# A change to a kernel

A Trainium2 kernel in raw Bass. Each change is traced through the code before it is run; then its result is given, and at the end why.

## The inputs

From the reference program:

~~~python
D_MODEL = 1024
BATCH = 1
SEQ = 256
DEPTH = 2
N_HEADS = 8
N_KV_HEADS = 2
HEAD_DIM = 64
ATTN_WIDTH = N_HEADS * HEAD_DIM
KV_WIDTH = N_KV_HEADS * HEAD_DIM
WINDOW = 128
BLOCK = 128
ROPE_DIM = HEAD_DIM // 4
ROPE_THETA = 500000.0
CONV_WIDTH = D_MODEL - ATTN_WIDTH
CONV_K = 3
MIX_WIDTH = ATTN_WIDTH + CONV_WIDTH
IN_WIDTH = ATTN_WIDTH + 2 * KV_WIDTH + 3 * CONV_WIDTH
SPLITS = (ATTN_WIDTH, ATTN_WIDTH + KV_WIDTH, ATTN_WIDTH + 2 * KV_WIDTH,
          ATTN_WIDTH + 2 * KV_WIDTH + CONV_WIDTH, ATTN_WIDTH + 2 * KV_WIDTH + 2 * CONV_WIDTH)
N_EXPERT_GROUPS = 4
EXPERTS_PER_GROUP = 8
N_EXPERTS = N_EXPERT_GROUPS * EXPERTS_PER_GROUP
TOP_K = 2
D_EXPERT = 512
MOE_BLOCK = 256
EPS = 1e-6
NEG_INF = -1e30
N_MIXERS = 2
D_FF = 2816
POOL_WINDOWS = (2, 4, 8, 16)
N_POOL_GROUPS = 4
POOL_GROUP = D_MODEL // N_POOL_GROUPS
N_HEADS_2 = 16
HEAD_DIM_2 = D_MODEL // N_HEADS_2
N_KV_GROUPS = 4
HEADS_PER_GROUP = N_HEADS_2 // N_KV_GROUPS
ROPE_DIM_2 = HEAD_DIM_2 // 4
def setup_inputs(seed=0):
    out = dict(first_inputs(seed))
    for name, value in second_inputs(seed + 1).items():
        if name != "x":
            out[name + "_2"] = value
    return out
def setup_inputs(seed=0):
    import zlib
    import numpy as np
    out = dict(_drawn_inputs(seed))
    spreads = {}
    factors = {'attn_sink': 8.0,
     'norm_conv_out': 2.841,
     'b_router_group': 18.464,
     'b_router_expert': 14.942,
     'nsa_cmp_pos_k_2': 7.785,
     'norm_attn_out': 3.454,
     'norm_ffn': 3.694}
    for name, (base, spread) in spreads.items():
        noise = np.random.default_rng([zlib.crc32(name.encode()), seed]).standard_normal(out[name].shape)
        drawn = base * np.exp(spread * noise) if base else spread * noise
        out[name] = __import__('jax').numpy.asarray(drawn.astype(out[name].dtype))
    for name, factor in factors.items():
        out[name] = (out[name] * factor).astype(out[name].dtype)
    return out
~~~

## The kernel

This version passes the check below. Parts that the changes do not touch are left out, as marked.

~~~python
from contextlib import ExitStack
import numpy as np
import concourse.bass as bass
from concourse import mybir
F32 = mybir.dt.float32
F32R = mybir.dt.float32r
I32 = mybir.dt.int32
ALU = mybir.AluOpType
ACT = mybir.ActivationFunctionType
AX_X = mybir.AxisListType.X
P = 128
SEQ, D = 256, 1024
TT = SEQ // P
KT = D // P
EPS = 1e-6
DH = 64
SCALE = DH ** -0.5
BIG = 1e30
NE, NG = 32, 4
DE = 512
CAP = 64
PAIRS = NE // 2
MORE = SEQ // CAP - 1
FAR = 1e4
FF = 2816
NCMP = 15
ROPE = 16
THETA = 500000.0
# ... lines 29 to 38 stand in the diff
_at = 0
for _n, _w in (("ident", P), ("upper", P), ("ones", P), ("fold", CAP), ("iota", CAP), ("tie", NG + NE), ("rope_c", TT * ROPE),
# ... lines 41 to 44 left out
def constants():
    c = np.zeros((P, N_CONSTS), np.float32)
    def put(name, a):
        lo, hi = CONSTS[name]
# ... lines 49 to 81 left out
class Follow:
    def __init__(self, step=None):
        self.step, self.n, self.p, self.per = step, {}, None, {}
    def past(self, sem, k=1):
        self.n[sem.name] = (sem, self.n.get(sem.name, (sem, 0))[1] + k)
    def to(self, sem, k=1):
        self.past(sem, k)
        v = self.n[sem.name][1]
        if self.p is not None:
            v = self.p * self.per[sem.name] + (v - self.per[sem.name] * self.first)
        return v
    def after(self, sem, k):
        return self.n.get(sem.name, (sem, 0))[1] + k
    def enter(self, p, per, first=0):
        self.p, self.per, self.first = p, {s.name: k for s, k in per.items()}, first
        self.was = {k: v for k, v in self.n.items()}
    def leave(self, passes):
        got = {k: v[1] - self.was.get(k, (0, 0))[1] for k, v in self.n.items()}
        got = {k: v for k, v in got.items() if v}
        want = {k: v for k, v in self.per.items() if v}
        assert got == want, (got, want)
        for k, v in got.items():
            self.n[k] = (self.n[k][0], self.n[k][1] + v * (passes - 1))
        self.p = None
def build(nc, a, out, stages):
    ctx = ExitStack()
    with ctx:
        def sb(name, shape, dt=F32):
            return ctx.enter_context(nc.sbuf_tensor(name, shape, dt))
        def sem(name):
            return ctx.enter_context(nc.semaphore(name))
        PS = ctx.enter_context(nc.psum_tensor("PS", [P, 8, 512], F32))
        ring = sb("ring", [P, RING, 4096])
        x = sb("x", [P, TT, D])
        hp = sb("hp", [P, TT, D])
# ... lines 117 to 122 stand in the diff
        split = nc.alloc_sbuf_tensor_at("split", [P, SPLIT, 2, HALF], F32R, offset=work_at)
        S_COLS = SPLIT * 2 * HALF
        hid = nc.alloc_sbuf_tensor_at("hid", [P, 4, 2 * CAP], F32R, offset=work_at + 4 * S_COLS)
        H_COLS = 4 * 2 * CAP
        hT_high = nc.alloc_sbuf_tensor_at("hT_high", [P, KT, SEQ], F32R, offset=hT_at)
        hT_low = nc.alloc_sbuf_tensor_at("hT_low", [P, KT, SEQ], F32R, offset=work_at + 4 * S_COLS)
        ffn_hid = nc.alloc_sbuf_tensor_at("ffn_hid", [P, 2, 2, SEQ], F32R,
                                          offset=work_at + 4 * (S_COLS + KT * SEQ))
        xs = nc.alloc_sbuf_tensor_at("xs", [P, 2, KT, 2 * CAP], F32R, offset=hT_at)
        gT = sb("gT", [P, 9, KT])
        cw = sb("cw", [P, 2, 3, 4])
        gaT = sb("gaT", [P, 2, 4])
        gcT = sb("gcT", [P, 2, 4])
# ... lines 136 to 143 stand in the diff
        small = sb("small", [P, 64])
        epsb = sb("epsb", [P, 1])
        flag_f = sb("flag_f", [P, 1])
        flag = sb("flag", [P, 1], I32)
        def const(name, parts=P):
            lo, hi = CONSTS[name]
            return cst[0:parts, lo:hi]
        ident, upper, ones = const("ident"), const("upper"), const("ones")
        ss, root, rstd = small[:, 0:2], small[:, 2:4], small[:, 4:6]
# ... lines 153 to 166 left out
        S = Fields()
        S.set_up = sem("set_up")
        S.const_loaded = sem("const_loaded")
        S.x_loaded = sem("x_loaded")
        S.mix_param_loaded = sem("mix_param_loaded")
        S.param_loaded = sem("param_loaded")
        S.means_loaded = sem("means_loaded")
        S.x_stored = sem("x_stored")
        S.dve_step = sem("dve_step")
        S.act_step = sem("act_step")
        S.x_ready = sem("x_ready")
        S.root_ready = sem("root_ready")
        S.h_ready = sem("h_ready")
        S.hT_psum = sem("hT_psum")
        S.hT_even = sem("hT_even")
        S.hT_odd = sem("hT_odd")
        S.projected = sem("projected")
        S.act_took = sem("act_took")
        S.dve_took = sem("dve_took")
        S.turned_q = sem("turned_q")
        S.q_turned_act = sem("q_turned_act")
        S.q_turned_dve = sem("q_turned_dve")
        S.scored = sem("scored")
        S.masked = sem("masked")
        S.maxed = sem("maxed")
        S.exped = sem("exped")
        S.turned = sem("turned")
        S.turned_taken = sem("turned_taken")
        S.valued = sem("valued")
        S.o_taken = sem("o_taken")
        S.conv_gain = sem("conv_gain")
        S.conv_ss = sem("conv_ss")
        S.conv_root = sem("conv_root")
        S.ya_root = sem("ya_root")
        S.ya_psum = sem("ya_psum")
        S.yaT_ready = sem("yaT_ready")
        S.half_done = sem("half_done")
        S.acc_done = sem("acc_done")
        S.routed = sem("routed")
        S.gate_e = sem("gate_e")
        S.gate_exp = sem("gate_exp")
        S.marked = sem("marked")
        S.ranked = sem("ranked")
        S.flag_ready = sem("flag_ready")
        S.moe_added = sem("moe_added")
        S.ffn_high = sem("ffn_high")
        S.ffn_low = sem("ffn_low")
        S.ffn_used = sem("ffn_used")
        S.ffn_silu = sem("ffn_silu")
        S.ffn_step = sem("ffn_step")
        S.ffn_h = sem("ffn_h")
        S.hT_low = sem("hT_low")
        S.scaled = sem("scaled")
        S.z_built = sem("z_built")
        S.z_pos = sem("z_pos")
        S.hidden = sem("hidden")
        S.hc_ready = sem("hc_ready")
        S.compressed = sem("compressed")
        S.kc_ready = sem("kc_ready")
        S.cscored = sem("cscored")
        S.csub = sem("csub")
        S.cexp = sem("cexp")
        S.p_ready = sem("p_ready")
        S.p_turned = sem("p_turned")
        S.pT_ready = sem("pT_ready")
        S.cvalued = sem("cvalued")
        S.o_first = sem("o_first")
        S.gB_loaded = [sem(f"gB_loaded{i}") for i in range(2)]
        S.loaded = [sem(f"ring_loaded{i}") for i in range(RING)]
        def expert_sems(tag, loaded=None):
# ... lines 237 to 242 stand in the diff
            s.x_made = sem(f"x_made_{tag}")
            s.gu_taken = sem(f"gu_taken_{tag}")
# ... lines 245 to 251 stand in the diff
            s.onehot = sem(f"onehot_{tag}")
            s.onehot_g = sem(f"onehot_g_{tag}")
            s.step = sem(f"step_{tag}")
            s.loaded = loaded or [sem(f"ring_loaded{i}_{tag}") for i in range(RING)]
            return s
        M = expert_sems("moe", S.loaded)
        OV = {l: expert_sems(f"more{l}") for l in range(2) if f"moe{l}" in stages}
# ... lines 259 to 277 left out
        MB = mixer_views()
        def moe_views():
            c = Carve(S_COLS + H_COLS)
            b = Fields()
# ... lines 282 to 289 stand in the diff
            b.posv = c(TT, MORE * NE + 2)
            b.gatev = c(TT, MORE * NE + 2)
# ... lines 292 to 295 left out
            b.oh1, b.oh2, b.mk = c(TT, NE), c(TT, NE), c(TT, NE)
# ... lines 297 to 302 stand in the diff
            b.sF = c(2, SEQ)
            return b
# ... lines 305 to 310 stand in the diff
            b.qnT, b.qrT = c(8, SEQ), c(8, SEQ)
# ... lines 312 to 334 left out
        def z_view(s, g, r, h):
            src = PS[DH * (g % 2):DH * (g % 2 + 1), s, (g // 2) * SEQ:(g // 2 + 1) * SEQ]
            src = src.rearrange("p (n j r) -> p r j n", j=8, r=2)[:, r, :, h:h + NCMP]
# ... lines 338 to 353 left out
        def half_of(first, b, kind):
# ... lines 355 to 358 left out
            src = ring[:, r, 0:KT * width].rearrange("p (k n) -> p k n", k=KT)
            return src[:, :, (b % 2) * BLOCK:(b % 2 + 1) * BLOCK], r
# ... lines 361 to 381 stand in the diff
            def wide(src, lo, hi, used, k):
                load(cols(0, KT, hi - lo), src[:, lo:hi].rearrange("(p k) n -> p k n", k=KT), used, k)
# ... lines 384 to 386 left out
            def expert_src(l, e, which):
                if which == "down":
                    return a["w_expert_down"][l, e].rearrange("(f p) n -> p f n", p=P)
                return a["w_expert_" + which][l, e].rearrange("(p k) n -> p k n", k=KT)
            PAIR = (("gate", 0), ("up", 0), ("gate", 1), ("down", 0), ("up", 1), ("down", 1))
            def pair_loads(l, s, e0, wait, ff):
                for j, (which, e) in enumerate(PAIR):
# ... lines 394 to 413 stand in the diff
                sp.wait_ge(S.flag_ready, w.to(S.flag_ready))
# ... lines 415 to 430 stand in the diff
            def ffn_loads(i, j):
# ... lines 432 to 448 left out
            sp.dma_start(x[:, :, :], a["x"][0].rearrange("(t p) d -> p t d", p=P)).then_inc(S.x_loaded, 16)
# ... lines 450 to 466 left out
        gains = []
        def gain_list():
            g2 = a["norm_gains_2"]
            src = {"moe0": [a["norm_ffn"][0]], "moe1": [a["norm_ffn"][1]], "final": [a["norm_final"]],
# ... lines 471 to 473 left out
        gains = gain_list()
        N_PARAMS = [0, 0]
        @block.gpsimd
        def _(pool):
            w = Follow()
            def par(dst, src, first=False):
                pool.dma_start(dst, src).then_inc(S.mix_param_loaded if first else S.param_loaded, 16)
                N_PARAMS[0 if first else 1] += 16
            with nc.allow_non_contiguous_dma(reason="small parameters, transposed"):
# ... lines 483 to 491 left out
                for l in range(2):
# ... lines 493 to 495 left out
                    par(rbias[:, l, NG:], a["b_router_expert"][l].partition_broadcast(P))
                mixer_params(1)
# ... lines 498 to 504 stand in the diff
                for s, name in enumerate(("nsa_cmp_pos_k_2", "nsa_cmp_pos_v_2")):
# ... lines 506 to 512 stand in the diff
                if i + 1 < len(gains) and st < stages.index("pool") <= gains[i + 1][0] if "pool" in stages else False:
# ... lines 514 to 520 stand in the diff
            n = [0]
# ... lines 522 to 603 left out
            def mixer(l):
# ... lines 605 to 628 left out
                for part in range(2):
# ... lines 630 to 638 left out
                    src = MB.yaT if part else MB.yc
                    wv = view(slot(), 4, D)
                    for t in range(TT):
                        for h in range(2):
                            for c in range(4):
                                last = pe.matmul(PS[:, 4 * part + 2 * t + h, :], src[:, c, t * P:(t + 1) * P],
                                                 wv[:, c, h * 512:(h + 1) * 512], start=(c == 0), stop=(c == 3))
# ... lines 646 to 654 stand in the diff
                            last = pe.matmul(PS[:, 4 + b, (k % 4) * P:(k % 4 + 1) * P],
                                             hp[:, t, k * P:(k + 1) * P], EB.OH[:, t, :],
                                             start=(t == 0), stop=(t == 1))
                    last.then_inc(s.gathered, 1)
# ... lines 659 to 664 stand in the diff
                                last = pe.matmul(PS[:, 4 + m, :], xs[:, e, 4 * h + k, :], wv[:, k, :],
# ... lines 666 to 668 left out
                def turn_sums():
                    for m in range(2):
                        for ft in range(4):
                            lo = (4 * m + ft) * CAP
                            last = pe.matmul(PS[:, 6, lo:lo + CAP], EB.gu[:, m, ft * P:(ft + 1) * P], const("fold"),
                                             start=True, stop=True)
                    last.then_inc(s.gu_turned, 1)
# ... lines 676 to 681 stand in the diff
                                for c in range(2):
                                    last = pe.matmul(PS[:, 6 + c, :], hid[:, 2 * h + k, :],
                                                     wv[:, k, c * 512:(c + 1) * 512],
                                                     start=(h == 0 and k == 0 and part == 0),
# ... lines 686 to 708 stand in the diff
                        for t in range(TT):
# ... lines 710 to 712 left out
                    pe.wait_ge(s.gu_taken, f.to(s.gu_taken, 2))
                    turn_sums()
                    wide_sums(1, 0, 4)
                    pe.wait_ge(s.g_taken, f.to(s.g_taken))
                    pe.wait_ge(s.h_made, f.to(s.h_made))
                    down(6)
                    wide_sums(1, 1, 8)
                    combine(0)
                    pe.wait_ge(s.gu_taken, f.to(s.gu_taken, 2))
# ... lines 722 to 732 stand in the diff
                for t in range(TT):
                    for k in range(KT):
                        last = pe.matmul(PS[:, 4, t * 64:t * 64 + NG + NE], hT[:, k, t * P:(t + 1) * P],
                                         wr[:, l, k, :], start=(k == 0), stop=(k == KT - 1))
                last.then_inc(S.routed, 1)
                pe.wait_ge(S.marked, w.to(S.marked))
                pe.matmul(PS[:, 5, 0:NE], upper, EB.mk[:, 0, :], start=True, stop=True)
                pe.matmul(PS[:, 5, NE:2 * NE], ones, EB.mk[:, 0, :], start=True, stop=False)
                pe.matmul(PS[:, 5, NE:2 * NE], upper, EB.mk[:, 1, :], start=False, stop=True)
# ... lines 742 to 748 stand in the diff
                pe.wait_ge(S.flag_ready, w.to(S.flag_ready))
# ... lines 750 to 756 stand in the diff
                    bank = 4 + 2 * (b % 2) + (kind == "up")
# ... lines 758 to 767 left out
                def down(b):
                    pe.wait_ge(S.ffn_low, w.to(S.ffn_low))
                    pe.wait_ge(S.ffn_h, w.to(S.ffn_h))
                    for ft in range(2):
                        for t in range(TT):
                            for hpart, part in ((0, 0), (0, 1), (1, 0)):
                                wv = split[:, buffer_of(b, "down"), part, :].rearrange("p (k n) -> p k n", k=2)
                                for c in range(2):
                                    last = pe.matmul(PS[:, 2 * t + c, :], ffn_hid[:, hpart, ft, t * P:(t + 1) * P],
                                                     wv[:, ft, c * 512:(c + 1) * 512], start=False, stop=False,
                                                     skip_group_check=True)
# ... lines 779 to 795 left out
                for k in range(LOADS["ffn"]):
# ... lines 797 to 803 stand in the diff
                            pe.wait_ge(S.h_ready, w.to(S.h_ready))
# ... lines 805 to 915 left out
        def _(act):
# ... lines 917 to 919 left out
            def copy(o, i):
                return act.activation(o, i, ACT.Copy)
# ... lines 922 to 972 left out
            def mixer(l):
# ... lines 974 to 993 left out
                copy(MB.kT[:, 0, :], PS[:, 7, 0:SEQ]).then_inc(S.q_turned_act, 1)
# ... lines 995 to 1008 left out
                for c in range(4):
                    if c % 2 == 0:
                        act.wait_ge(S.ya_psum, w.to(S.ya_psum))
# ... lines 1012 to 1018 stand in the diff
                        act.wait_ge(s.loaded[r], f.to(s.loaded[r], 16))
                    copy(split[:, u % SPLIT, 0, :], ring[:, r, (u % 2) * HALF:(u % 2 + 1) * HALF]) \
                        .then_inc(s.high_made, 1)
                def high_x(b):
                    act.wait_ge(s.gathered, f.to(s.gathered))
                    copy(xs[:, :, 4 * b:4 * b + 4, 0:CAP].rearrange("p e k s -> p k e s"),
                         PS[:, 4 + b, :].rearrange("p (k e s) -> p k e s", k=4, e=2)).then_inc(s.x_high, 1)
                def silu():
                    act.wait_ge(s.gu_turned, f.to(s.gu_turned))
                    act.activation(EB.sE.rearrange("p a b -> p (a b)"), PS[:, 6, 0:4 * CAP], ACT.Silu) \
# ... lines 1029 to 1044 stand in the diff
                    take_up()
                    high(6)
                    silu()
                    act.wait_ge(s.half_used, f.to(s.half_used))
                    high(7)
                    act.wait_ge(s.half_used, f.to(s.half_used))
                    high(8)
                    take_gate()
# ... lines 1053 to 1059 stand in the diff
                    act.wait_ge(s.half_used, f.to(s.half_used))
                    take_up()
                    if more:
# ... lines 1063 to 1074 stand in the diff
                    high(u)
                high_x(0)
                high_x(1)
                per = {s.half_used: UNITS, s.gathered: 2, s.gu_turned: 2}
# ... lines 1079 to 1084 left out
            def moe(l):
                norm()
                take_hT(None)
                act.wait_ge(S.gate_e, w.to(S.gate_e))
# ... lines 1089 to 1099 stand in the diff
                counted[0] = first_slot(name)
            def ffn(name):
                norm()
                take_hT(FFN_GAIN[name], hT_high)
                def high(b, kind):
                    src, r = half_of(first_slot(name), b, kind)
# ... lines 1106 to 1220 left out
        def _(v):
# ... lines 1222 to 1322 left out
            def mixer(l):
# ... lines 1324 to 1362 left out
                def finish(i, u, o, fac):
                    v.tensor_tensor(MB.ya[:, u.t, u.g * 256:(u.g + 1) * 256].rearrange("p (r d) -> p r d", r=4),
                                    o, fac.unsqueeze(2).to_broadcast([P, 4, DH]), ALU.mult).then_inc(S.o_taken, 1)
# ... lines 1366 to 1368 left out
                for root_sem, o, i, bank in ((S.conv_root, rstdc, rootc, 0), (S.ya_root, rstd, root, 4)):
# ... lines 1370 to 1372 left out
                    for t in range(TT):
# ... lines 1374 to 1380 stand in the diff
                    for t in range(TT):
                        last = v.tensor_tensor(EB.OH[:, t, :].rearrange("p (e s) -> p e s", e=2), iota,
                                               pos[:, t, bass.ds(e, 2)].unsqueeze(2).to_broadcast([P, 2, CAP]),
                                               ALU.is_equal)
                    last.then_inc(s.onehot, 1)
                    v.wait_ge(s.onehot, f.to(s.onehot))
# ... lines 1387 to 1394 stand in the diff
                    v.tensor_tensor(at[:, :, :, CAP:], PS[:, 4 + b, :].rearrange("p (k e s) -> p k e s", k=4, e=2),
                                    at[:, :, :, 0:CAP], ALU.subtract).then_inc(s.x_made, 1)
                def hidden():
                    v.wait_ge(s.silu_done, f.to(s.silu_done))
                    v.tensor_tensor(EB.sE, PS[:, 6, 4 * CAP:].rearrange("p (k s) -> p k s", k=4), EB.sE, ALU.mult) \
                        .then_inc(s.step, 1)
                    v.wait_ge(s.step, f.to(s.step))
                    v.tensor_copy(hid[:, :, 0:CAP], EB.sE).then_inc(s.step, 1)
                    v.wait_ge(s.step, f.to(s.step))
                    v.tensor_tensor(hid[:, :, CAP:], EB.sE, hid[:, :, 0:CAP], ALU.subtract).then_inc(s.h_made, 1)
                def one_pair(e, more):
                    low(3)
                    for t in range(TT):
                        for part in range(2):
                            last = v.tensor_tensor(EB.OHg[:, t, :, part * CAP:(part + 1) * CAP],
                                                   EB.OH[:, t, :].rearrange("p (e s) -> p e s", e=2),
                                                   gate[:, t, bass.ds(e, 2)].unsqueeze(2).to_broadcast([P, 2, CAP]),
                                                   ALU.mult)
                    last.then_inc(s.onehot_g, 1)
# ... lines 1414 to 1433 stand in the diff
                low(0)
                low(1)
                low(2)
                low_x(0)
# ... lines 1438 to 1444 stand in the diff
                v.wait_ge(s.combined, f.to(s.combined, passes))
# ... lines 1446 to 1448 left out
            def first_best(vals, n, key, best, hot, tie, top):
                v.tensor_reduce(top, vals, AX_X, ALU.max).then_inc(S.dve_step, 1)
# ... lines 1451 to 1453 left out
                v.tensor_tensor(key, key, tie.unsqueeze(1).to_broadcast([P, TT, n]), ALU.mult).then_inc(S.dve_step, 1)
                v.wait_ge(S.dve_step, w.to(S.dve_step))
                v.tensor_reduce(best, key, AX_X, ALU.max).then_inc(S.dve_step, 1)
# ... lines 1457 to 1459 left out
            def moe(l):
                norm(gain=gain_rows())
                take_hT(None)
                B = EB
                tie = const("tie")
                gm, gs, pg, m1, d, e2, m2, g1, g2, best = (B.s[:, i, :] for i in (0, 1, 2, 3, 4, 5, 6, 7, 8, 9))
                def over(ap, n):
# ... lines 1467 to 1497 left out
                v.tensor_tensor(g1, g2, pg, ALU.mult).then_inc(S.dve_step, 1)
                v.wait_ge(S.dve_step, w.to(S.dve_step))
                v.tensor_tensor(g2, g1, e2, ALU.mult).then_inc(S.dve_step, 1)
                v.wait_ge(S.dve_step, w.to(S.dve_step))
                v.memset(B.gate[:, :, NE:NE + 2], 0.0).then_inc(S.dve_step, 1)
                v.wait_ge(S.dve_step, w.to(S.dve_step))
                v.memset(B.pos[:, :, NE:NE + 2], FAR).then_inc(S.dve_step, 1)
                v.wait_ge(S.dve_step, w.to(S.dve_step))
                v.tensor_tensor(B.oh1, B.oh1, over(g1, NE), ALU.mult).then_inc(S.dve_step, 1)
                v.wait_ge(S.dve_step, w.to(S.dve_step))
                v.tensor_tensor(B.oh2, B.oh2, over(g2, NE), ALU.mult).then_inc(S.dve_step, 1)
                v.wait_ge(S.dve_step, w.to(S.dve_step))
                v.tensor_tensor(B.gate[:, :, 0:NE], B.oh1, B.oh2, ALU.add).then_inc(S.dve_step, 1)
                v.wait_ge(S.dve_step, w.to(S.dve_step))
                v.tensor_scalar(B.key, B.mk, -FAR, FAR, ALU.mult, ALU.add).then_inc(S.dve_step, 1)
                v.wait_ge(S.dve_step, w.to(S.dve_step))
                v.wait_ge(S.ranked, w.to(S.ranked))
                v.tensor_tensor(B.pos[:, :, 0:NE], PS[:, 5, 0:2 * NE].rearrange("p (t n) -> p t n", t=TT),
                                B.key, ALU.add).then_inc(S.dve_step, 1)
                v.wait_ge(S.dve_step, w.to(S.dve_step))
                v.tensor_reduce(flag_f[:, :], PS[:, 5, 2 * NE:3 * NE], AX_X, ALU.max).then_inc(S.dve_step, 1)
# ... lines 1519 to 1525 stand in the diff
                with v.If(most > CAP):
                    f = Follow(OV[l].step)
                    v.memset(B.gatev[:, :, MORE * NE:], 0.0).then_inc(f.step, 1)
                    v.wait_ge(f.step, f.to(f.step))
                    v.memset(B.posv[:, :, MORE * NE:], FAR).then_inc(f.step, 1)
                    v.wait_ge(f.step, f.to(f.step))
                    for r in range(MORE):
                        v.tensor_copy(B.gatev[:, :, r * NE:(r + 1) * NE], B.gate[:, :, 0:NE]).then_inc(f.step, 1)
                        v.wait_ge(f.step, f.to(f.step))
# ... lines 1535 to 1541 stand in the diff
            def ffn(name):
# ... lines 1543 to 1545 left out
                v.wait_ge(S.hT_odd, w.after(S.hT_odd, 0))
                v.wait_ge(S.hT_even, w.after(S.hT_odd, 0))
# ... lines 1548 to 1551 left out
                def low(b, kind):
                    src, _ = half_of(first_slot(name), b, kind)
                    v.wait_ge(S.ffn_high, w.to(S.ffn_high))
                    at = split[:, buffer_of(b, kind), :, :].rearrange("p a (k n) -> p a k n", k=KT)
                    v.tensor_tensor(at[:, 1], src, at[:, 0], ALU.subtract).then_inc(S.ffn_low, 1)
# ... lines 1557 to 1737 left out
~~~

## The check

Each version is built for the chip and then run in the instruction-level simulator with its race detector on. The run must end, and the outputs must be finite and agree with the reference within bounds. A version can fail by a data race, a semaphore race, a deadlock, NaN or inf, wrong values, a read of memory that it has not written, or a refusal by the build. The simulator fills memory that was never written with NaN and refuses most reads of bytes that still belong to an earlier tile.

## Change 1, to the kernel above

~~~diff
--- before.py
+++ after.py
@@ -29,10 +29,11 @@
 RING = 6
 HALF = 2048
 SPLIT = 3
+LOW_V = 1280
 UNITS = 2 * RING
 BLOCK = 256
 BLOCKS = FF // BLOCK
-WORK = 15904
+WORK = 16928
 STAGES = ["mix0", "moe0", "mix1", "moe1", "final", "ffn00", "pool", "ffn01", "ffn10", "nsa", "ffn11"]
 LOADS = {"mix": 7, "moe": RING * PAIRS, "fin": 0, "ffn": 18, "poo": 1, "nsa": 10}
 CONSTS = {}
@@ -117,6 +118,7 @@
         hT = sb("hT", [P, KT, SEQ])
         hT_at = nc.sbuf_base - 4 * KT * SEQ
         gB = sb("gB", [P, 2, D])
+        gB_at = nc.sbuf_base - 4 * 2 * D
         cst = sb("cst", [P, N_CONSTS])
         work = sb("work", [P, WORK])
         work_at = nc.sbuf_base - 4 * WORK
@@ -136,8 +138,7 @@
         wr = sb("wr", [P, 2, KT, NG + NE])
         rbias = sb("rbias", [P, 2, NG + NE])
         sink = sb("sink", [P, 2, 8])
-        rows1 = sb("rows1", [33, D])
-        pbias, zeros = rows1[0:1, :], rows1[32:33, 0:512]
+        zeros = sb("zeros", [1, P])[:, :]
         w2k = sb("w2k", [P, 2, 2 * DH])
         w2v = sb("w2v", [P, 2, DH])
         cpos = sb("cpos", [P, 2, 16])
@@ -237,6 +238,7 @@
             s = Fields()
             s.high_made = sem(f"high_made_{tag}")
             s.low_made = sem(f"low_made_{tag}")
+            s.low_rest = sem(f"low_rest_{tag}")
             s.half_used = sem(f"half_used_{tag}")
             s.gathered = sem(f"gathered_{tag}")
             s.x_high = sem(f"x_high_{tag}")
@@ -245,7 +247,8 @@
             s.gu_turned = sem(f"gu_turned_{tag}")
             s.silu_done = sem(f"silu_done_{tag}")
             s.h_made = sem(f"h_made_{tag}")
-            s.y_taken = sem(f"y_taken_{tag}")
+            s.y_high = sem(f"y_high_{tag}")
+            s.y_made = sem(f"y_made_{tag}")
             s.oh_turned = sem(f"oh_turned_{tag}")
             s.g_taken = sem(f"g_taken_{tag}")
             s.combined = sem(f"combined_{tag}")
@@ -282,8 +285,10 @@
             top = c.at
             b.gu = c(2, DE)
             b.sE = c(4, CAP)
-            b.G = c(2, SEQ)
+            b.gs = c(8)
             b.OH = c(TT, P)
+            c.at += 2 * SEQ
+            c.at += D
             b.OHg = c(TT, 2, P)
             b.pos = c(TT, NE + 2)
             b.gate = c(TT, NE + 2)
@@ -297,6 +302,10 @@
             b.s = c(12, TT)
             return b
         EB = moe_views()
+        marks_at = work_at + 4 * (S_COLS + H_COLS + 2 * DE + 4 * CAP + 8 + TT * P)
+        marks = nc.alloc_sbuf_tensor_at("marks", [P, 2, SEQ], F32R, offset=marks_at)
+        y_high = [nc.alloc_sbuf_tensor_at(f"y_high{l}", [P, 2, 512], F32R, offset=gB_at + 4 * D * l) for l in range(2)]
+        y_low = nc.alloc_sbuf_tensor_at("y_low", [P, 2, 512], F32R, offset=marks_at + 4 * 2 * SEQ)
         def ffn_views():
             c = Carve(S_COLS + KT * SEQ + 2 * 2 * SEQ)
             b = Fields()
@@ -305,6 +314,7 @@
         FB = ffn_views()
         pool_means = work[:, 0:2048].rearrange("p (a b c) -> p a b c", a=TT, b=4)
         pool_f = work[:, 2048:4096].rearrange("p (a b) -> p a b", a=TT)
+        pbias = work[0:1, 4096:4096 + D]
         def nsa_views():
             c = Carve()
             b = Fields()
@@ -361,21 +371,24 @@
         FFN_GAIN = {"ffn00": 2, "ffn01": 3, "ffn10": 4, "ffn11": 6}
         def first_slot(stage):
             return sum(LOADS[name[:3]] for name in stages[:stages.index(stage)])
+        MIX_PARAMS, PARAMS = 16 * 7, 16 * (8 + 6 + 6 + 1 + 2 + 1 + 4)
         block = ctx.enter_context(nc.Block())
         @block.sync
         def _(sp):
             w = Follow()
             free = []
             n = [0]
-            def load(dst, src, used, k, passed=None):
+            def load(dst, src, used, k, passed=None, rest=None):
                 r = n[0] % RING
                 if n[0] >= RING:
-                    s, m, over = free[n[0] - RING]
+                    s, m, over, also = free[n[0] - RING]
+                    if also:
+                        sp.wait_ge(also, w.to(also, m))
                     if over:
                         w.past(over)
                     sp.wait_ge(s, w.to(s, m))
                 sp.dma_start(dst(r), src).then_inc(S.loaded[r], 16)
-                free.append((used, k, passed))
+                free.append((used, k, passed, rest))
                 n[0] += 1
             def cols(r_, k, width):
                 return lambda r: ring[:, r, 0:k * width].rearrange("p (k n) -> p k n", k=k)
@@ -394,20 +407,21 @@
                     r = (n[0] + j) % RING
                     if wait:
                         sp.wait_ge(s.low_made, ff.to(s.low_made, 2))
+                        sp.wait_ge(s.low_rest, ff.to(s.low_rest, 2))
                     k = 4 if which == "down" else KT
                     dst = ring[:, r, :].rearrange("p (k n) -> p k n", k=k)
                     sp.dma_start(dst, expert_src(l, e0 + e, which)).then_inc(s.loaded[r], 16)
             def moe_loads(l):
                 for which, e in PAIR:
                     load(cols(0, 4 if which == "down" else KT, D if which == "down" else DE),
-                         expert_src(l, e, which), M.low_made, 2)
-                per = {M.low_made: UNITS}
+                         expert_src(l, e, which), M.low_made, 2, rest=M.low_rest)
+                per = {M.low_made: UNITS, M.low_rest: UNITS}
                 with sp.Fori(1, PAIRS) as p:
                     w.enter(p, per, first=1)
                     pair_loads(l, M, 2 * p, True, w)
                     w.leave(PAIRS - 1)
                 for which, e in PAIR:
-                    free.append((M.low_made, 2, None))
+                    free.append((M.low_made, 2, None, M.low_rest))
                 n[0] += RING
             def more_loads(l):
                 s = OV[l]
@@ -415,16 +429,20 @@
                 most = sp.value_load(flag[0:1, 0:1], min_val=0, max_val=SEQ)
                 with sp.If(most > CAP):
                     sp.wait_ge(M.low_made, w.after(M.low_made, UNITS))
+                    sp.wait_ge(M.low_rest, w.after(M.low_rest, UNITS))
                     v = Follow()
                     pair_loads(l, s, 0, False, v)
                     with sp.Fori(1, MORE * PAIRS) as q:
-                        v.enter(q, {s.low_made: UNITS}, first=1)
+                        v.enter(q, {s.low_made: UNITS, s.low_rest: UNITS}, first=1)
                         pair_loads(l, s, (q % PAIRS) * 2, True, v)
                         v.leave(MORE * PAIRS - 1)
                     sp.wait_ge(s.low_made, v.to(s.low_made, UNITS))
+                    sp.wait_ge(s.low_rest, v.to(s.low_rest, UNITS))
             def mixer_loads(l):
                 wi = a["w_in"][l]
                 for lo, hi, k in ((0, 512, 2), (512, 768, 1), (1280, 1792, 2), (1792, 2304, 2), (768, 1280, 2)):
+                    if n[0] == 2:
+                        sp.wait_ge(S.mix_param_loaded, MIX_PARAMS)
                     wide(wi, lo, hi, S.projected, k)
                 rows(a["w_out"][l], 512, 1024, S.acc_done, 1)
                 rows(a["w_out"][l], 0, 512, S.acc_done, 1)
@@ -498,7 +516,6 @@
                 for n, src in enumerate((a["norm_mix"][1], g2[0, 0], g2[0, 4], g2[1, 0], g2[1, 2], g2[1, 4])):
                     par(gT[:, n + 1, :], src.rearrange("(p k) -> p k", k=KT))
                 par(gT[:, 7, :], g2[0, 2].rearrange("(k p) -> p k", p=P))
-                par(pbias[:, :], a["pool_b_2"].rearrange("o g e -> o (g e)"))
                 for h in range(2):
                     par(w2k[:, :, h * DH:(h + 1) * DH], a["nsa_cmp_wk2_2"][0].rearrange("(c p) d -> p c d", p=P))
                 par(w2v[:, :, :], a["nsa_cmp_wv2_2"][0].rearrange("(c p) d -> p c d", p=P))
@@ -506,7 +523,27 @@
                     for r in range(2):
                         par(cpos[r * DH:(r + 1) * DH, s, :],
                             a[name][0].rearrange("(j r) d -> r d j", r=2)[r])
+            def experts(s, f, first, passes):
+                with pool.Fori(0, passes) as p:
+                    f.enter(p, {s.high_made: UNITS})
+                    for u in range(UNITS):
+                        lo = (u % 2) * HALF
+                        pool.wait_ge(s.high_made, f.to(s.high_made))
+                        pool.tensor_tensor(split[:, u % SPLIT, 1, LOW_V:],
+                                           ring[:, (first + u // 2) % RING, lo + LOW_V:lo + HALF],
+                                           split[:, u % SPLIT, 0, LOW_V:], ALU.subtract).then_inc(s.low_rest, 1)
+                    f.leave(passes)
+            def moe(l):
+                first = first_slot(f"moe{l}")
+                experts(M, w, first, PAIRS)
+                pool.wait_ge(S.flag_ready, w.to(S.flag_ready))
+                most = pool.value_load(flag[0:1, 0:1], min_val=0, max_val=SEQ)
+                with pool.If(most > CAP):
+                    experts(OV[l], Follow(), first, MORE * PAIRS)
+            layers = [l for l in range(2) if f"moe{l}" in stages]
             for i, (st, src) in enumerate(gains):
+                while layers and i >= 2 and gains[i - 2][0] >= stages.index(f"moe{layers[0]}"):
+                    moe(layers.pop(0))
                 if i >= 2:
                     pool.wait_ge(S.x_ready, gains[i - 2][0] + 1)
                 pool.dma_start(gB[:, i % 2, :], src.partition_broadcast(P)).then_inc(S.gB_loaded[i % 2], 16)
@@ -514,7 +551,10 @@
                     pool.wait_ge(S.x_ready, stages.index("pool"))
                     pool.dma_start(pool_means, a["means"].rearrange("(t p) w q -> p t w q", p=P)) \
                         .then_inc(S.means_loaded, 16)
-        MIX_PARAMS, PARAMS = N_PARAMS
+                    pool.dma_start(pbias, a["pool_b_2"].rearrange("o g e -> o (g e)")).then_inc(S.means_loaded, 16)
+            while layers:
+                moe(layers.pop(0))
+        assert N_PARAMS == [MIX_PARAMS, PARAMS], N_PARAMS
         @block.tensor
         def _(pe):
             w = Follow()
@@ -646,9 +686,9 @@
                     last.then_inc(S.acc_done, 1)
             def clear_acc():
                 for b in range(4):
-                    pe.matmul(PS[:, b, :], zeros[:, 0:P], zeros[:, :], start=True, stop=False,
+                    pe.matmul(PS[:, b, :], zeros, cst[0:1, 0:512], start=True, stop=False,
                               skip_group_check=True)
-            def experts(s, f, passes, y):
+            def experts(s, f, passes, y_high):
                 def gather(b):
                     for k in range(4 * b, 4 * b + 4):
                         for t in range(TT):
@@ -659,6 +699,7 @@
                 def wide_sums(e, m, u):
                     for h in range(2):
                         pe.wait_ge(s.low_made, f.to(s.low_made))
+                        pe.wait_ge(s.low_rest, f.to(s.low_rest))
                         for k in range(4):
                             for part in range(2):
                                 wv = split[:, (u + h) % SPLIT, part, :].rearrange("p (k n) -> p k n", k=4)
@@ -676,6 +717,7 @@
                 def down(u):
                     for h in range(2):
                         pe.wait_ge(s.low_made, f.to(s.low_made))
+                        pe.wait_ge(s.low_rest, f.to(s.low_rest))
                         for k in range(2):
                             for part in range(2):
                                 wv = split[:, (u + h) % SPLIT, part, :].rearrange("p (k n) -> p k n", k=2)
@@ -686,23 +728,24 @@
                                                      stop=(h == 1 and k == 1 and part == 1))
                         last.then_inc(s.half_used, 1)
                 def combine(e):
-                    pe.wait_ge(s.y_taken, f.to(s.y_taken))
+                    pe.wait_ge(s.y_made, f.to(s.y_made))
                     for t in range(TT):
                         for c in range(2):
-                            last = pe.matmul(PS[:, 2 * t + c, :], EB.G[:, e, t * P:(t + 1) * P],
-                                             y[:, c * 512:(c + 1) * 512], start=False, stop=False,
-                                             skip_group_check=True)
+                            for y in (y_high, y_low):
+                                last = pe.matmul(PS[:, 2 * t + c, :], marks[:, e, t * P:(t + 1) * P], y[:, c, :],
+                                                 start=False, stop=False, skip_group_check=True)
                     return last
                 clear_acc()
                 pe.wait_ge(s.onehot, f.to(s.onehot))
                 gather(0)
                 gather(1)
-                per = {s.onehot: 1, s.x_made: 2, s.low_made: UNITS, s.onehot_g: 1, s.g_taken: 1, s.gu_taken: 4,
-                       s.h_made: 2, s.y_taken: 2}
-                with pe.Fori(0, passes) as p:
-                    f.enter(p, per)
+                per = {s.onehot: 1, s.x_made: 2, s.low_made: UNITS, s.low_rest: UNITS, s.onehot_g: 1, s.g_taken: 1, s.gu_taken: 4,
+                       s.h_made: 2, s.y_made: 2}
+                def one_pair(behind):
                     pe.wait_ge(s.x_made, f.to(s.x_made, 2))
                     wide_sums(0, 0, 0)
+                    if behind:
+                        combine(1).then_inc(s.combined, 1)
                     wide_sums(0, 1, 2)
                     pe.wait_ge(s.onehot_g, f.to(s.onehot_g))
                     for e in range(2):
@@ -722,11 +765,15 @@
                     turn_sums()
                     pe.wait_ge(s.onehot, f.to(s.onehot))
                     gather(0)
+                    gather(1)
                     pe.wait_ge(s.h_made, f.to(s.h_made))
                     down(10)
-                    gather(1)
-                    combine(1).then_inc(s.combined, 1)
-                    f.leave(passes)
+                one_pair(False)
+                with pe.Fori(1, passes) as p:
+                    f.enter(p, per, first=1)
+                    one_pair(True)
+                    f.leave(passes - 1)
+                combine(1).then_inc(s.combined, 1)
                 f.past(s.x_made, 2)
             def moe(l):
                 transpose_h()
@@ -742,7 +789,7 @@
                 pe.matmul(PS[:, 5, 2 * NE:3 * NE], ones, EB.mk[:, 0, :], start=True, stop=False)
                 pe.matmul(PS[:, 5, 2 * NE:3 * NE], ones, EB.mk[:, 1, :], start=False, stop=True) \
                     .then_inc(S.ranked, 1)
-                experts(M, w, PAIRS, gB[:, l, :])
+                experts(M, w, PAIRS, y_high[l])
                 n[0] += RING * PAIRS
                 for r in range(RING):
                     w.past(S.loaded[r], 16 * PAIRS)
@@ -750,7 +797,7 @@
                 pe.wait_ge(S.moe_added, w.to(S.moe_added))
                 most = pe.value_load(flag[0:1, 0:1], min_val=0, max_val=SEQ)
                 with pe.If(most > CAP):
-                    experts(OV[l], Follow(), MORE * PAIRS, gB[:, l, :])
+                    experts(OV[l], Follow(), MORE * PAIRS, y_high[l])
             def ffn():
                 transpose_h()
                 def wide_sums(b, kind):
@@ -797,7 +844,7 @@
                     w.past(S.loaded[n[0] % RING], 16)
                     n[0] += 1
             def pool_mix():
-                pe.wait_ge(S.means_loaded, w.to(S.means_loaded, 16))
+                pe.wait_ge(S.means_loaded, w.to(S.means_loaded, 32))
                 for c in range(KT):
                     for t in range(TT):
                         if c == 0:
@@ -1012,7 +1059,7 @@
                     act.activation(MB.yaT[:, c, :], PS[:, 4 + c // 2, (c % 2) * SEQ:(c % 2 + 1) * SEQ], ACT.Copy,
                                    scale=gaT[:, l, c:c + 1]).then_inc(S.yaT_ready, 1)
                 w.past(S.acc_done, 2)
-            def experts(s, f, first, passes, y):
+            def experts(s, f, first, passes, y_high):
                 def high(u):
                     r = (first + u // 2) % RING
                     if u % 2 == 0:
@@ -1029,16 +1076,19 @@
                         .then_inc(s.silu_done, 1)
                 def take_gate():
                     copy(EB.gu[:, 0, :], PS[:, 4, :]).then_inc(s.gu_taken, 1)
+                def take_gate_scaled():
+                    act.activation(EB.gu[:, 0, :], PS[:, 4, :], ACT.Copy, scale=ones[:, 0:1]).then_inc(s.gu_taken, 1)
                 def take_up():
                     copy(EB.gu[:, 1, :], PS[:, 5, :]).then_inc(s.gu_taken, 1)
-                def take_y():
-                    copy(y.rearrange("p (c n) -> p c n", c=2), PS[:, 6:8, :]).then_inc(s.y_taken, 1)
+                def high_y(e):
+                    act.activation(y_high[:, :, :], PS[:, 6:8, :], ACT.Copy, scale=EB.gs[:, e:e + 1]) \
+                        .then_inc(s.y_high, 1)
                 def one_pair(more):
                     act.wait_ge(s.half_used, f.to(s.half_used))
                     high(3)
                     act.wait_ge(s.half_used, f.to(s.half_used))
                     high(4)
-                    take_gate()
+                    take_gate_scaled()
                     act.wait_ge(s.half_used, f.to(s.half_used))
                     high(5)
                     act.wait_ge(s.half_used, f.to(s.half_used))
@@ -1053,7 +1103,7 @@
                     act.wait_ge(s.half_used, f.to(s.half_used))
                     high(9)
                     act.wait_ge(s.half_used, f.to(s.half_used))
-                    take_y()
+                    high_y(0)
                     high(10)
                     act.wait_ge(s.half_used, f.to(s.half_used))
                     high(11)
@@ -1063,12 +1113,12 @@
                         high(12)
                     silu()
                     high_x(0)
+                    high_x(1)
                     act.wait_ge(s.half_used, f.to(s.half_used))
                     if more:
                         high(13)
                     act.wait_ge(s.half_used, f.to(s.half_used))
-                    take_y()
-                    high_x(1)
+                    high_y(1)
                     if more:
                         high(14)
                 for u in range(SPLIT):
@@ -1089,11 +1139,11 @@
                 act.activation(EB.ge, EB.gd, ACT.Exp).then_inc(S.gate_exp, 1)
                 act.wait_ge(S.gate_e, w.to(S.gate_e))
                 act.activation(EB.s[:, 5, :], EB.s[:, 4, :], ACT.Exp).then_inc(S.gate_exp, 1)
-                experts(M, w, first_slot(f"moe{l}"), PAIRS, gB[:, l, :])
+                experts(M, w, first_slot(f"moe{l}"), PAIRS, y_high[l])
                 act.wait_ge(S.flag_ready, w.to(S.flag_ready))
                 most = act.value_load(flag[0:1, 0:1], min_val=0, max_val=SEQ)
                 with act.If(most > CAP):
-                    experts(OV[l], Follow(), first_slot(f"moe{l}"), MORE * PAIRS, gB[:, l, :])
+                    experts(OV[l], Follow(), first_slot(f"moe{l}"), MORE * PAIRS, y_high[l])
             def count_loads(name):
                 for k in range(counted[0], first_slot(name)):
                     w.past(S.loaded[k % RING], 16)
@@ -1374,7 +1424,7 @@
                         v.scalar_tensor_tensor(x[:, t, :], psum_rows(bank)(t), o[:, t:t + 1], x[:, t, :],
                                                ALU.mult, ALU.add).then_inc(S.x_ready if bank and t else S.dve_step, 1)
                         v.wait_ge(S.x_ready if bank and t else S.dve_step, w.to(S.x_ready if bank and t else S.dve_step))
-            def experts(s, f, first, passes, pos, gate):
+            def experts(s, f, first, passes, pos, gate, y_high):
                 f.step = s.step
                 iota = const("iota").unsqueeze(1).to_broadcast([P, 2, CAP])
                 def tokens_of(e):
@@ -1387,8 +1437,12 @@
                 def low(u):
                     r = (first + u // 2) % RING
                     v.wait_ge(s.high_made, f.to(s.high_made))
-                    v.tensor_tensor(split[:, u % SPLIT, 1, :], ring[:, r, (u % 2) * HALF:(u % 2 + 1) * HALF],
-                                    split[:, u % SPLIT, 0, :], ALU.subtract).then_inc(s.low_made, 1)
+                    v.tensor_tensor(split[:, u % SPLIT, 1, 0:LOW_V], ring[:, r, (u % 2) * HALF:(u % 2) * HALF + LOW_V],
+                                    split[:, u % SPLIT, 0, 0:LOW_V], ALU.subtract).then_inc(s.low_made, 1)
+                def low_y(e):
+                    v.wait_ge(s.y_high, f.to(s.y_high))
+                    v.scalar_tensor_tensor(y_low[:, :, :], PS[:, 6:8, :], EB.gs[:, e:e + 1], y_high[:, :, :],
+                                           ALU.mult, ALU.subtract).then_inc(s.y_made, 1)
                 def low_x(b):
                     v.wait_ge(s.x_high, f.to(s.x_high))
                     at = xs[:, :, 4 * b:4 * b + 4, :].rearrange("p e k s -> p k e s")
@@ -1414,20 +1468,26 @@
                     low(4)
                     low(5)
                     v.wait_ge(s.oh_turned, f.to(s.oh_turned))
-                    v.tensor_copy(EB.G.rearrange("p a b -> p (a b)"), PS[:, 7, :]).then_inc(s.g_taken, 1)
+                    v.tensor_reduce(EB.gs[:, 0:2], PS[:, 7, :].rearrange("p (e q) -> p e q", e=2), AX_X, ALU.max)
+                    v.tensor_scalar(marks.rearrange("p a b -> p (a b)"), PS[:, 7, :], 0.0, None, ALU.is_gt) \
+                        .then_inc(s.g_taken, 1)
                     low(6)
                     hidden()
                     low(7)
                     tokens_of(e + 2)
-                    for u in (8, 9, 10, 11):
-                        low(u)
+                    low(8)
+                    low(9)
+                    low_y(0)
+                    low(10)
+                    low(11)
                     if more:
                         low(12)
                     hidden()
                     low_x(0)
+                    low_x(1)
                     if more:
                         low(13)
-                    low_x(1)
+                    low_y(1)
                     if more:
                         low(14)
                 tokens_of(0)
@@ -1438,7 +1498,7 @@
                 low_x(1)
                 with v.Fori(0, passes - 1) as p:
                     f.enter(p, {s.high_made: UNITS, s.onehot: 1, s.x_high: 2, s.oh_turned: 1, s.silu_done: 2,
-                                s.step: 4})
+                                s.step: 4, s.y_high: 2})
                     one_pair(2 * p, True)
                     f.leave(passes - 1)
                 one_pair(2 * (passes - 1), False)
@@ -1519,7 +1579,7 @@
                 v.wait_ge(S.dve_step, w.to(S.dve_step))
                 v.tensor_copy(flag[:, :], flag_f[:, :]).then_inc(S.flag_ready, 1)
                 v.wait_ge(S.flag_ready, w.to(S.flag_ready))
-                experts(M, w, first_slot(f"moe{l}"), PAIRS, B.pos, B.gate).then_inc(S.moe_added, 1)
+                experts(M, w, first_slot(f"moe{l}"), PAIRS, B.pos, B.gate, y_high[l]).then_inc(S.moe_added, 1)
                 v.wait_ge(S.moe_added, w.to(S.moe_added))
                 w.step = S.dve_step
                 most = v.value_load(flag[0:1, 0:1], min_val=0, max_val=SEQ)
@@ -1535,7 +1595,7 @@
                         v.tensor_scalar(B.posv[:, :, r * NE:(r + 1) * NE], B.pos[:, :, 0:NE],
                                         float(CAP * (r + 1)), None, ALU.subtract).then_inc(f.step, 1)
                         v.wait_ge(f.step, f.to(f.step))
-                    experts(OV[l], f, first_slot(f"moe{l}"), MORE * PAIRS, B.posv, B.gatev).then_inc(f.step, 1)
+                    experts(OV[l], f, first_slot(f"moe{l}"), MORE * PAIRS, B.posv, B.gatev, y_high[l]).then_inc(f.step, 1)
                     v.wait_ge(f.step, f.to(f.step))
                 v.tensor_copy(flag_f[:, :], rstd[:, 0:1]).then_inc(S.x_ready, 1)
                 v.wait_ge(S.x_ready, w.to(S.x_ready))
~~~

### Trace

1. Hunks in order.
- Constants: `LOW_V = 1280`, `WORK` 15904 to 16928.
- Buffers: `gB_at` added, `rows1` dropped, `zeros` becomes [1,128].
- Semaphores: `low_rest`, `y_high`, `y_made` added; `y_taken` removed.
- moe views: `G` becomes `gs`, `marks`, `y_low`; `y_high[l]` lies over gB.
- `pbias` moves to work[0:1, 4096:5120].
- SP: ring reuse also waits `low_rest`; one wait on `mix_param_loaded`.
- GpSimd: computes columns 1280:2048 of every low half; `moe(l)` joins its queue; `pbias` DMA moved.
- PE: clear from cst, combine in two F32R parts, `combine(1)` delayed by a pair.
- ACT: `high_y`, both `high_x` together.
- DVE: `gs`, `marks`, `low_y`, reordered calls.

2. Do the carved views fit? In columns: 12288 + 512 = 12800; `gu` 1024 gives 13824; `sE` 256 gives 14080; `gs` 8 gives 14088; `OH` 256 gives 14344. `marks_at` adds S_COLS + H_COLS + 1024 + 256 + 8 + 256, also 14344. `marks` 512 reaches 14856, `y_low` 1024 reaches 15880, OHg 16392, pos 16460, gate 16528, posv 16724, gatev 16920. That is within 16928. Lines 292 to 295 are left out, but the router temporaries cannot follow gatev in either version, and moving pos upward only widens any room below it.

3. Total SBUF: work grows 4096 bytes, `rows1` gives back 4096, and `zeros` takes 512. N_CONSTS is not printed, so the total cannot be formed; the net growth is 512 bytes per partition.

4. Clearing: `zeros` [1,128] against `cst[0:1, 0:512]`, both on partition 0. ident 128, upper 128, ones 128, fold 64, iota 64 make exactly 512 finite columns, so the product is zero. The memset of `zeros` is on a left-out line under the same name.

5. `pbias`: two DMAs add 32 to `means_loaded`, and PE waits for 32, the full count. The bytes are split buffer 1 of ffn00; the queue has already waited `x_ready` for that stage. pool_f ends at column 4096, so no overlap. `MIX_PARAMS` is 112 and `PARAMS` 448; the printed calls give 6, 1, 2, 1 and 4 of the terms, the rest are left out.

6. Low halves. ACT raises `high_made` for unit u; DVE writes 0:1280 and GpSimd 1280:2048 of split[u%3,1]. PE waits for both in `wide_sums` and `down`: 8 + 4 = 12 each per pair, matching UNITS. ACT rewrites a buffer for u+3 only after `half_used` of u, which follows both. Ring reuse: SP waits two of each per slot; first looped trip p=1 has raw 2, giving 12 + 2 − 12 = 2; the last six slots carry `low_rest` in `free`. GpSimd touches only SBUF, so no PSUM rule is met.

7. Queue place of `moe(l)`: gains 0 and 1 go out first; at i=2 `gains[0][0]` = 1 meets stage 1, so moe(0) runs before the wait for `x_ready`. moe(1) runs at i=3. That presumes the gain order moe0, moe1, final shown by the list. No needed DMA is trapped behind it.

8. PE restructure. `y_made`: the first pair takes 1; a looped pair takes `combine(1)` then `combine(0)`, so at p=1 the values are 2 and 3; the tail takes 2·passes. Per pass 2, as declared. `combined` rises passes − 1 times in the loop and once after. `x_made` and `onehot` totals are unchanged.

9. Banks 6 and 7. Delayed `combine(1)` waits `y_made` before the next OHg turn into bank 7 and before `turn_sums` into bank 6, so `high_y(1)` and `low_y(1)` have finished reading. `marks` is rewritten after `oh_turned`, which follows `combine(1)` on PE. The Trainium skill's TensorE page says matmuls start and complete in program order, so that increment covers the earlier reads.

10. Does `high_y` meet the right count? `half_used` per pair: gate 2, up 4, gate of expert 1 6, `down(6)` 8, up 10, `down(10)` 12. ACT takes `high_y(0)` after the eighth and `high_y(1)` after the twelfth. Expert 0's `y_high` is overwritten only after `down(10)`, issued behind `combine(0)`.

11. `gs` has no increment of its own. ACT reads it after `down(6)`, which PE issues after `g_taken` on the following DVE instruction; the PSUM page of the Trainium skill calls VectorE's queue strict FIFO, and engine-attached increments fire at completion. `low_y` on DVE goes through `y_high`, so the same chain orders it.

12. New order around gathers: PE does both gathers after `gu_taken` of both halves, so banks 4 and 5 are free, then waits `h_made`. ACT: silu, both `high_x`, then the eleventh `half_used`. DVE: hidden, both `low_x`, low(13), `low_y(1)`. No cycle: `h_made` precedes both `low_x`, and gathers need `onehot` and `gu_taken`.

13. Values: each slot row has at most one token, so the maximum over its 256 tokens is its gate and `PS > 0` is its mark. An empty slot gives 0 and 0. y·gs splits into F32R high and remainder, and marks are exact. `low_y` has one PSUM input and one SBUF input, which the PSUM page of the Trainium skill allows. The duplicated rows for the two hidden halves each carry the gate.

14. Does the new GpSimd read of `flag` have an order against DVE's `flag` write in moe1? After `value_load` in moe0 its next increments are the overflow `low_rest`, the gain for a stage after moe1, and moe1's own `low_rest`. When the branch is taken, PE waits the overflow `low_rest` and DVE waits `combined`, so the load is ordered. When it is not taken, no printed wait orders them, though the mixer of layer 1 lies between. The router biases are scaled up by 18 and 15, which favours a load above 64; the actual counts are not shown.

15. Weighing: counts, banks and sizes close. The riskiest new access is GpSimd's write into split part 1, closed by `pe.wait_ge(s.low_rest, f.to(s.low_rest))`. The one open place is the `flag` reload on a path where moe0 does not overflow; it would be a data race there. The forecast is a pass, with that race as the chief doubt.

Verdict before the run: it passes the check (chance of passing: 66 in 100).

### Result

The version failed with a data race.

~~~text
RaceCondition: Single-core race (core 0)
WRITE(flag) without proper synchronization with prior op READ(flag) which is Pool_sequencer instruction #481, but this WRITE is only synchronized with Pool_sequencer instructions through #478.
Prior Instruction I-648 :  PL TensorLoad wait:S[flag_ready]>=1 out=[R[Pool_tmp_load_flag_647]] in=[dt.int32@flag_set:[[1, 1], [1, 1]]] 
Current Instruction I-10279 : DVE TensorCopy wait:S[dve_step]>=154 out=[dt.int32@flag_set:[[1, 128], [1, 1]]] in=[dt.float32@flag_f_set:[[1, 128], [1, 1]]]  update:S[flag_ready]++1
~~~

## Trying a fix

Step 14's open place: I-648 is GpSimd's load of `flag` in moe0, and DVE's rewrite I-10279 knows GpSimd only through #478, short of #481. DVE needs a GpSimd increment issued after that load; the i = 2 gain DMA, second on `gB_loaded[0]`, already supplies one.

~~~diff
--- before.py
+++ after.py
@@ -1578,4 +1578,6 @@
                 v.tensor_reduce(flag_f[:, :], PS[:, 5, 2 * NE:3 * NE], AX_X, ALU.max).then_inc(S.dve_step, 1)
                 v.wait_ge(S.dve_step, w.to(S.dve_step))
+                if l:
+                    v.wait_ge(S.gB_loaded[0], 32)
                 v.tensor_copy(flag[:, :], flag_f[:, :]).then_inc(S.flag_ready, 1)
                 v.wait_ge(S.flag_ready, w.to(S.flag_ready))
~~~

GpSimd issues the third gain after `moe(0)` and its load, so the full 32 orders the load before the second `flag` write. That DMA needs only `x_ready` at 2, which the end of moe0 gives, so no cycle forms. The next DMA on this semaphore waits for the final stage. The counts kept by `w` and all buffers stay as they were. The remaining risk is a later fault that the early stop hid. Chance of passing: 83 in 100.

The patched version passed the check.

The run confirms that waiting for the third gain orders GpSimd's load before the second `flag` write; the patched version was not run on a chip. It cures the fault and keeps the whole change. Given up is the freedom to write moe1's `flag` before that gain has landed. The forecast's `x_ready` at 2 and "waits for the final stage" rest on the partly left-out gain list. An increment placed directly behind the load would not.

## Why change 1 failed

The deciding rule, from the code and the race message, is that the writer of a word that another engine loads with `value_load` must first wait, directly or through others, for an increment that the loading engine gives after its load. In the passing kernel GpSimd never read `flag`, and the engines that did go on to produce work for layer 1 that DVE consumes.

On a chip a late load would take moe0's branch on moe1's count. The Trainium skill's architecture page calls the engines independent, but GpSimd would have to lag through all of layer 1's mixer, so whether harm would follow is unclear.

The trace in hindsight. Step 14 found the exact pair and said "no printed wait orders them", yet left it open. Two assumptions did that: "the mixer of layer 1 lies between", which is distance and no ordering, and the idea that bias factors favour a load above 64, which no printed count supports. Step 15 then weighed a named unordered access as a doubt below a pass. The printed code was enough to expect a race on the path without overflow: there no printed DVE wait before the second `flag` write needs an increment that GpSimd issues after `value_load`.

Step 11 holds. Strict FIFO puts the `gs` write ahead of the following instruction, so `g_taken` at that instruction's completion covers it, and `low_y` waits behind it through `y_high`. The Trainium skill's VectorE page warns that the drain alone does not make a same-engine read after a write safe; it reports that one intervening operation removed the staleness, and the write of `marks` lies between the `gs` write and DVE's own `low_y`. The patched version leaves those lines alone and passed, so the simulator did not object; that settles nothing for a chip.

To carry over. When a change gives another engine a branch on a shared flag word that is later rewritten, follow that engine's increments after the load on each path, above all the one where the branch is not taken. If on a path that can run the writer waits for none of them before its rewrite, directly or through another engine, forecast a race, however much work lies between.
